# A change to a kernel

A Trainium2 kernel in raw Bass. Each change is traced through the code before it is run; then its result is given, and at the end why.

## The inputs

From the reference program:

~~~python
D_MODEL = 1024
BATCH = 1
SEQ = 256
DEPTH = 2
GRID_W = 64
CTX_LEN = 256
RET_HEADS = 4
RET_DK = 128
RET_DV = 256
RET_CHUNK = 128
RET_GAMMA_EXP0 = 5
NA_HEADS = 8
NA_DH = 64
NA_KH_MAX = 8
NA_KW = 16
FOU_GROUPS = 4
FOU_DG = 128
N_BRANCH = 3
D_FF = 2816
ROPE_BASE = 10000.0
LN_EPS = 1e-6
RET_QK_W = RET_HEADS * RET_DK
RET_V_W = RET_HEADS * RET_DV
NA_W = NA_HEADS * NA_DH
FOU_W = FOU_GROUPS * FOU_DG
SPLIT_SIZES = (RET_QK_W, RET_QK_W, RET_V_W, RET_V_W, NA_W, NA_W, NA_W, FOU_W, N_BRANCH * D_MODEL)
SPLIT_POINTS = tuple(sum(SPLIT_SIZES[:i + 1]) for i in range(len(SPLIT_SIZES) - 1))
D_IN = sum(SPLIT_SIZES)
DEEPNORM_ALPHA = (2 * DEPTH) ** 0.25
DEEPNORM_BETA = (8 * DEPTH) ** -0.25
kernel_name = 'hybrid_retention_natten_fnet_prefix_trunk'
~~~

The reference program's inputs, by name, type and shape:

~~~text
x: float32 [1, 256, 1024]
c: float32 [1, 1024]
ctx: float32 [1, 256, 1024]
c_ctx: float32 [1024]
ada_w: float32 [2, 1024, 9216]
ada_b: float32 [2, 9216]
ln_w: float32 [2, 3, 1024]
ln_b: float32 [2, 3, 1024]
ffa_w1: float32 [2, 1024, 2816]
ffa_w3: float32 [2, 1024, 2816]
ffa_w2: float32 [2, 2816, 1024]
mix_w_in: float32 [2, 1024, 8192]
ret_decay_logit: float32 [2, 2, 4]
ret_gn_w: float32 [2, 1024]
ret_gn_b: float32 [2, 1024]
ret_w_out: float32 [2, 1024, 1024]
na_rpb: float32 [2, 8, 15, 31]
na_w_out: float32 [2, 512, 1024]
fou_w_out: float32 [2, 512, 1024]
mix_w_o: float32 [2, 1024, 1024]
ffb_w1: float32 [2, 1024, 2816]
ffb_w3: float32 [2, 1024, 2816]
ffb_w2: float32 [2, 2816, 1024]
~~~

## The kernel

This version passes the check below. Parts that the changes do not touch are left out, as marked.

~~~python
import itertools
from contextlib import ExitStack
import concourse.bass as bass
from concourse import mybir
F32 = mybir.dt.float32
F32R = mybir.dt.float32r
ALU = mybir.AluOpType
ACT = mybir.ActivationFunctionType
AXX = mybir.AxisListType.X
P = 128
D = 1024
KD = D // P
SEQ = CTX = 256
TOK = SEQ + CTX
NT = TOK // P
LT = SEQ // P
DEPTH = 2
FF = 2816
KF = FF // P
# ... lines 20 to 26 left out
EPS = 1e-6
# ... lines 28 to 30 left out
RING = 4
TAIL = RING
# ... lines 33 to 77 left out
def trunk(nc, io, out):
# ... lines 79 to 81 left out
    with ctx:
        def sem(name):
            return ctx.enter_context(nc.semaphore(name))
        def sb(name, shape, dt=F32, scope=ctx):
            return scope.enter_context(nc.sbuf_tensor(name, shape, dt))
        ps = ctx.enter_context(nc.psum_tensor("ps", [P, 8, 512], F32))
        adaT = sb("adaT", [P, DEPTH, 72])
        modT = sb("modT", [P, 2, 2, KD, 2])
# ... lines 90 to 101 left out
        st = sb("st", [P, 2, 2, 12])
        mv = sb("mv", [P, 2, NT, 4])
        vmean = sb("vmean", [P, 2, RH])
        rvs = sb("rvs", [P, 36, LT])
        rve, nhalf = rvs[:, 0:4], rvs[:, 4]
# ... lines 107 to 109 left out
        x = sb("x_res", [P, NT, D])
        raw = sb("raw", [P, RING, UN])
        wh = sb("wh", [P, RING, UN], F32R)
        wl = sb("wl", [P, RING, UN], F32R)
# ... lines 114 to 121 left out
        with Scope() as s:
            lnw, lnb = sb("lnw", [P, D], scope=s), sb("lnb", [P, D], scope=s)
            tA, tB = sb("tA", [P, 2, D], scope=s), sb("tB", [P, 2, D], scope=s)
            adarow = tA[0:72, 1, 0:2 * P].rearrange("p (l c) -> p l c", l=DEPTH)
            pad = tA[0:NH * RPB_R, 0, 0:DEPTH * TAB].rearrange("p (l c) -> p l c", l=DEPTH)
        with Scope() as s:
            rv = sb("rv", [P, NT, RH * DV], scope=s)
# ... lines 129 to 132 left out
        with Scope() as s:
            nkq = sb("nkq", [P, 2, 4, TOK], scope=s)
            nv = sb("nv", [P, NT, NH * DH], scope=s)
# ... lines 136 to 143 left out
        with Scope() as mix:
# ... lines 145 to 160 left out
            with Scope() as s:
                bias = sb("bias", [P, 2, LT, SEQ], scope=s)
# ... lines 163 to 165 left out
            with Scope() as s:
                ol = sb("ol", [P, KD, TOK], F32R, scope=s)
        tab = nc.dram_tensor("rpb_table", [DEPTH, NH, RPB_R, TAB], F32).ap()
        loaded = [sem(f"loaded{i}") for i in range(RING)]
        w_rounded, w_split, unit_done = sem("w_rounded"), sem("w_split"), sem("unit_done")
        c_in, ident_in, const_in, pad_zero, pad_in, tab_in, dist_in, dft_in, adab_in = [
            sem(n) for n in ("c_in", "ident_in", "const_in", "pad_zero", "pad_in", "tab_in", "dist_in", "dft_in", "adab_in")]
        x_in, tables_set, c_sig, c_silu = [sem(n) for n in ("x_in", "tables_set", "c_sig", "c_silu")]
        lg_abs, lg_exp, lg_ready = sem("lg_abs"), sem("lg_exp"), sem("lg_ready")
        ada_loaded = [sem(f"ada_loaded{i}") for i in range(AR)]
# ... lines 176 to 183 stand in the diff
        rg_sig, rg_silu = sem("rg_sig"), sem("rg_silu")
        rope_mm, rope_done = sem("rope_mm"), sem("rope_done")
        dec_arg, dec_exp, dec_ready = sem("dec_arg"), sem("dec_exp"), sem("dec_ready")
        rv_tile, nv_tile, r_score, r_prob, r_out, r_sq, r_raw, r_var, r_vare, r_rstd, r_spread, r_taken, r_fin = [
            sem(n) for n in ("rv_tile", "nv_tile", "r_score", "r_prob", "r_out", "r_sq", "r_raw", "r_var", "r_vare", "r_rstd", "r_spread", "r_taken", "r_fin")]
        f_one, f_onec, f_two, f_hi, f_lo = [sem(n) for n in ("f_one", "f_onec", "f_two", "f_hi", "f_lo")]
        bias_in = [sem(f"bias_in{i}") for i in range(2)]
        bias_masked = sem("bias_masked")
        n_score, n_max, n_exp, n_jd, n_turn, n_turnc, n_out, n_hi, n_lo = [
# ... lines 193 to 199 stand in the diff
        def htiles(i):
            return NT if i < SUBS - 1 else LT
        def post0(i):
            return sum(tiles(j) for j in range(i))
        def pre0(i):
            return sum(htiles(j) for j in range(i))
        def both(i):
            return tiles(i) == NT
        def y_tiles(i):
            return i
        OUT_BANKS = ((6, 0, 2, 4), (6, 0, 2, 4), (2, 4, 6, 0), (6, 0, 2, 4), (6, 0), (2, 4))
        def h_bank(i, t):
            return OUT_BANKS[i - 1][t] if i else (2, 4, 6, 0)[t]
        def in_banks(i):
            return [h_bank(i, t) + j for t in range(LT) for j in range(2)]
# ... lines 215 to 239 left out
        def streams(i):
            return 2 if tiles(i) == NT else 1
# ... lines 242 to 253 left out
        def chunk_streams(s, w):
            return streams(s) if w == 2 else htiles(s) // LT
# ... lines 256 to 260 left out
        def load_bias(queue, l, h):
            for r in range(ROWS):
# ... lines 263 to 265 left out
                queue.dma_start(bias[part:part + GRID_W, h % 2, r // 2, :].rearrange("p (r c) -> p r c", r=ROWS), src)\
# ... lines 267 to 269 left out
        def _(sp):
            def unit(u, src):
                if u >= N_FIRST + RING:
                    sp.wait_ge(w_split, u - RING + 1)
                elif u >= RING:
                    sp.wait_ge(unit_done, u - RING + 1)
                s = u % RING
# ... lines 277 to 290 left out
            def rows(w, c0, n, k0=0, k1=KD):
                return w[k0 * P:k1 * P, bass.ds(c0, n)].rearrange("(k p) n -> p k n", p=P)
# ... lines 293 to 297 left out
            def ln_params(i):
# ... lines 299 to 301 left out
                elif i >= 1:
# ... lines 303 to 305 left out
            def ffn(i):
# ... lines 307 to 323 left out
                for q in range(KF * (2 if both(i) else 1)):
                    k0 = q % KF
                    unit(u + q, w2[k0 * P:(k0 + 1) * P, :].rearrange("(k p) n -> p k n", p=P))
# ... lines 327 to 375 left out
                sp.dma_start(out[0, t * P:(t + 1) * P, :], x[:, t, :]).then_inc(stored, 16)
            sp.wait_ge(stored, 16 * LT)
        @block.scalar
        def _(act):
            A = nc.scalar
            def rounded(u):
                if u >= END:
                    return
                s = u % RING
# ... lines 385 to 396 stand in the diff
                b = h_bank(i, t)
                y = ps[:, b:b + 2].rearrange("p a n -> p (a n)").rearrange("p (k n) -> p k n", k=KD)
                s = t // LT
                for k in range(KD):
# ... lines 401 to 407 stand in the diff
                sh_ = (stage_m if i % 3 == 1 else stage_f)[0]
                half, k0 = divmod(q, n)
                if q >= TAIL:
                    act.wait_ge(unit_done, u + q - TAIL + 1)
                if i % 3 == 1:
                    act.wait_ge(g_sum, 5 + 40 * (i // 3) + 5 * (k0 + 1))
                else:
                    act.wait_ge(ff_mul, 2 + ff0(i) + half_step(i, k0, half) + 1)
                A.activation(sh_[:, q % TAIL], src[:, k0, half * SEQ:(half + 1) * SEQ], ACT.Copy).then_inc(stage_hi, 1)
            def down(i, u, src, n):
                for q in range(TAIL, n * (2 if both(i) else 1)):
# ... lines 419 to 470 stand in the diff
                f, b = 2 * l * RH + h, (2 * l + 1) * RH + h
                act.wait_ge(dec_arg, RH * l + h + 1)
                if RH * l + h >= 1:
                    act.wait_ge(dec_ready, RH * l + h)
                A.activation(dec[:, h % 2, 0:2], dec[:, h % 2, 0:2], ACT.Exp)
                A.activation(dec2[:], dist[:, 2], ACT.Exp, scale=small[:, 5, f:f + 1])
                A.activation(dec[:, h % 2, 2:4], dist[:, 3], ACT.Exp, scale=small[:, 5, b:b + 1]).then_inc(dec_exp, 1)
            def retention(l):
                items, b = r_items[l], r0[l]
# ... lines 480 to 482 left out
                for t, (h, s) in enumerate(items):
# ... lines 484 to 489 left out
                    A.activation(rq2[:, t % 2], y, ACT.Square).then_inc(r_sq, 1)
                    A.copy(kq[:, h::4, s * SEQ:(s + 1) * SEQ], y).then_inc(r_raw, 1)
            def attention(l, N):
                items, b = n_items[l], n0[l]
                per = len(items) // NH
                for t in range(len(items) + 4):
                    if t < len(items):
# ... lines 497 to 500 left out
                        A.activation(prob[:, t % 3, 0:n], ps[:, SCORE_BANKS[t % 3], 0:n], ACT.Exp, bias=nmax[:, t % 3, 1:2],
                                     accum_out=nmax[:, t % 3, 2:3]).then_inc(n_exp, 1)
                    if 2 <= t < len(items) + 2:
# ... lines 504 to 507 left out
                            act.wait_ge(n_out, b + v - 1)
                        A.copy(probT[:, v % 2, 0:n], ps[:, 2 + v % 2, 0:n]).then_inc(n_turnc, 1)
                    if 0 <= t - (len(items) - RING) < RING:
                        rounded(AT["merge", l] + t - (len(items) - RING))
                    if t >= 4 and (t - 3) % (2 * per) == 0:
                        pr = (t - 3) // (2 * per) - 1
                        act.wait_ge(n_out, b + 2 * per * (pr + 1))
                        A.copy(ah[:, pr, 0:N], ps[:, 4 + pr % 2, 0:N]).then_inc(n_hi, 1)
            def mixer(l):
                i, N = 3 * l + 1, mid(l)
# ... lines 518 to 531 stand in the diff
                act.dma_start(dft_n[:], io["k_dft_n"]).then_inc(dft_in, 16)
                for p in range(4):
                    act.wait_ge(in_copied, 4 + in0[l] + max(n for n, (r, a, b) in enumerate(ret_steps(l)) if r // 2 == p) + 1)
                    if p >= 2:
                        act.wait_ge(rg_silu, 4 * l + p - 1)
                    A.activation(rp[:, p % 2].rearrange("p a n -> p (a n)").rearrange("p (a n) -> p a n", a=2)[:, :, 0:N],
                                 rgz[:, 2 * p:2 * p + 2, 0:N], ACT.Sigmoid).then_inc(rg_sig, 1)
                act.wait_ge(lg_ready, 1)
                decay(l, 0)
                u = AT["rv", l]
                for k in range(KD):
                    rounded(u + 4 + k)
                retention(l)
                u = AT["fu", l]
                for j in range(4):
                    rounded(u + 4 + j)
                for t, (gr, s) in enumerate(f_items[l]):
                    act.wait_ge(f_two, f0[l] + t + 1)
                    A.copy(fh[:, gr, s * SEQ:(s + 1) * SEQ], ps[:, 6 + t % 2, 0:SEQ]).then_inc(f_hi, 1)
# ... lines 551 to 554 left out
                for j in range(8):
                    rounded(u + 4 + j)
                u = AT["nv", l]
                for t in range(NT):
                    act.wait_ge(*((nv_tile, (NT - 1) * l + t + 1) if t < NT - 1 else (unit_done, u + 4)))
                    A.copy(nv[:, t], ps[:, t]).then_inc(nv_copied, 1)
                attention(l, N)
                for p in range(2):
                    A.copy(oh[:, 4 * p:4 * p + 4, 0:N], rgz[:, 4 * p:4 * p + 4, 0:N]).then_inc(o_hi, 1)
                u = AT["merge", l]
                def gate(v, mm, w):
                    act.wait_ge(unit_done, v + 2 * w + 1)
                    act.wait_ge(g_sum, 40 * l + 5 * mm + 2 * w + 1)
                    A.activation(sg[:, w, 0:N], ps[:, (0, 2, 5)[w], 0:N], ACT.Sigmoid).then_inc(g_sig, 1)
                for mm in range(KD):
                    v = u + 5 * mm
                    rounded(v + 4)
                    gate(v, mm, 0)
                    rounded(v + 5)
                    rounded(v + 6)
                    gate(v, mm, 1)
                    rounded(v + 7)
                    rounded(v + 8)
# ... lines 578 to 589 left out
            A.activation(c2s, c2[:], ACT.Sigmoid).then_inc(c_sig, 1)
# ... lines 591 to 608 left out
            A.activation(small[:, 0], lgt[:], ACT.Abs).then_inc(lg_abs, 1)
            act.wait_ge(lg_abs, 1)
            A.activation(small[:, 1], small[:, 0], ACT.Exp, scale=-1.0).then_inc(lg_exp, 1)
            for l in range(DEPTH):
                ffn(3 * l)
                begin(3 * l + 1, AT["ret_in", l])
                mixer(l)
                begin(3 * l + 2, AT["w13", 3 * l + 2])
                ffn(3 * l + 2)
                if 3 * l + 3 < SUBS:
                    begin(3 * l + 3, AT["w13", 3 * l + 3])
# ... lines 620 to 640 stand in the diff
                        if post and t < tiles(i - 1):
                            pool.wait_ge(post_stat, post0(i - 1) + t + 1)
                            rstd(0, t, post_rstd)
                    for t in range(LT * s, LT * s + LT):
                        if pre and t < htiles(i):
                            pool.wait_ge(pre_stat, pre0(i) + t + 1)
                            rstd(1, t, pre_rstd)
# ... lines 648 to 653 stand in the diff
                for t in range(len(r_items[l])):
                    pool.wait_ge(r_vare, r0[l] + t + 1)
                    G.tensor_tensor(rve[:, t % 4], rve[:, t % 4], nhalf, ALU.pow).then_inc(r_rstd, 1)
                for h in range(NH):
                    pool.wait_ge(bias_in[h % 2], 16 * ROWS * (l * NH // 2 + h // 2 + 1))
                    b = bias[:, h % 2].rearrange("p q (r c) -> p (q r) c", c=GRID_W)
                    G.tensor_tensor(b, b, wmask[:].unsqueeze(1).broadcast_to([P, LT * ROWS, GRID_W]), ALU.add)\
                     .then_inc(bias_masked, 1)
                norm(3 * l + 2, True, True)
                norm(3 * l + 3, True, 3 * l + 3 < SUBS)
        @block.vector
        def _(dve):
            V = nc.vector
            steps = [0]
            def link(ins):
                steps[0] += 1
                ins.then_inc(dve_step, 1)
                dve.wait_ge(dve_step, steps[0])
            def f(ap):
                return ap.bitcast(F32)
            def split(u):
# ... lines 675 to 677 left out
                s = u % RING
                V.tensor_tensor(wl[:, s, :], raw[:, s, :], f(wh[:, s, :]), ALU.subtract).then_inc(w_split, 1)
            def ada(i, n):
# ... lines 681 to 683 left out
                for st in range(chunk_streams(s, w)):
                    c = c2[:, st, kt:kt + 1]
                    if kt == 0:
                        if m:
                            dve.wait_ge(ada_mm, ada_sums(i) + (0, gate_halves(i + 1) - gate_halves(i), gate_halves(i + 1) - gate_halves(i) + 1)[n // KD])
                        ins = V.tensor_scalar(acc[:, st], araw[:, m % AR], c, None, ALU.mult)
                    else:
                        dve.wait_ge(ada_step, ada_ops[m - 1] + st + 1)
                        ins = V.scalar_tensor_tensor(out=acc[:, st], in0=araw[:, m % AR], scalar=c, in1=acc[:, st], op0=ALU.mult, op1=ALU.add)
                    ins.then_inc(ada_step, 1)
            def take_gates(i, st, banks):
                dve.wait_ge(gbias_in, 16 * (i + 1))
                for h in range(2):
                    dve.wait_ge(ada_mm, ada_sums(i) + 2 * st + h + 1)
                    w = slice(h * 512, (h + 1) * 512)
                    V.scalar_tensor_tensor(out=gateB[:, st, w], in0=ps[:, banks[h], :], scalar=float(DV), in1=gbias[:, w], op0=ALU.mult,
                                           op1=ALU.add).then_inc(gate_ready, 1)
            def take_mods(s, w, bank, scale):
                ns = htiles(s) // LT
# ... lines 703 to 705 left out
                V.scalar_tensor_tensor(out=modT[:, s % 2, w, :, 0:ns], in0=y[:, :, 0:ns], scalar=scale, in1=b, op0=ALU.mult,
                                       op1=ALU.add).then_inc(mods_ready, 1)
            def turned_mods(i, w):
                t = i + 1
                ns = htiles(t) // LT
                c = t % 3 * 3 * KD + w * KD
                dve.wait_ge(ada_mm, ada_sums(i + 1) - 1 + w)
                for st in range(ns):
                    b0 = free_bank(i, st)
                    y = ps[:, b0:b0 + 2].rearrange("p a n -> p (a n)").rearrange("p (k n) -> p k n", k=KD)
                    ins = V.tensor_reduce(modT[:, t % 2, w, :, st], y, AXX, ALU.add)
                link(ins)
                m = modT[:, t % 2, w, :, 0:ns]
                b = adaT[:, t // 3, c:c + KD].unsqueeze(2).broadcast_to([P, KD, ns])
                V.tensor_tensor(m, m, b, ALU.add).then_inc(mods_ready, 1)
            def next_mods(i, w, bank):
                dve.wait_ge(ada_mm, ada_sums(i + 1) - 1 + w)
                take_mods(i + 1, w, bank, float(DV))
            def stats(src, which, t, done):
# ... lines 725 to 731 stand in the diff
                dve.wait_ge(ln_in, 32 * i)
                if t == (LT if both(k) else 0):
                    dve.wait_ge(y_tile, y_tiles(k) + 1)
                else:
                    dve.wait_ge(unit_done, u + n * (1 + t // LT))
                dve.wait_ge(gate_ready, gate_halves(i))
                link(V.scalar_tensor_tensor(out=a, in0=ps[:, b:b + 2].rearrange("p a n -> p (a n)"),
                                            scalar=1.0 if k % 3 == 1 else 0.5, in1=gateB[:, t // LT], op0=ALU.mult, op1=ALU.mult))
                link(V.scalar_tensor_tensor(out=a, in0=x[:, t], scalar=ALPHA, in1=a, op0=ALU.mult, op1=ALU.add))
                stats(a, 0, t, post_stat)
            def front(i, t):
                a = tA[:, t % 2]
                dve.wait_ge(post_rstd, post0(i - 1) + t + 1)
                link(V.scalar_tensor_tensor(out=a, in0=a, scalar=mv[:, 0, t, 0:1], in1=lnw[:], op0=ALU.subtract, op1=ALU.mult))
                V.scalar_tensor_tensor(out=x[:, t], in0=a, scalar=mv[:, 0, t, 2:3], in1=lnb[:], op0=ALU.mult,
                                       op1=ALU.add).then_inc(x_ready, 1)
                if i < SUBS and t < htiles(i):
                    dve.wait_ge(x_ready, post0(i - 1) + t + 1)
                    stats(x[:, t], 1, t, pre_stat)
            def rest(i, t):
                dve.wait_ge(h_hi, pre0(i) + t + 1)
                V.tensor_tensor(hl[:, :, t * P:(t + 1) * P], tB[:, t % 2].rearrange("p (k n) -> p k n", k=KD),
                                f(hh[:, :, t * P:(t + 1) * P]), ALU.subtract).then_inc(h_lo, 1)
            def first_norm():
                ada(-1, 0)
                dve.wait_ge(x_in, 16 * NT)
                for t in range(NT):
# ... lines 759 to 764 stand in the diff
                dve.wait_ge(adab_copied, 1)
                for l in range(DEPTH):
                    b = adaT[:, l].rearrange("p (s w k) -> p s w k", w=3, k=KD)[:, :, 1, :]
                    ins = V.tensor_scalar(b, b, 1.0, None, ALU.add)
                link(ins)
                dve.wait_ge(unit_done, N_FIRST)
                take_mods(0, 1, 7, 1.0)
                dve.wait_ge(ada_mm, 1)
# ... lines 773 to 786 stand in the diff
                residual(i, 0)
                residual(i, 1)
# ... lines 789 to 796 stand in the diff
                sh_, sl_ = stage_m if i % 3 == 1 else stage_f
                half, k0 = divmod(q, n)
                dve.wait_ge(stage_hi, stage0(i) + q + 1)
                V.tensor_tensor(sl_[:, q % TAIL], src[:, k0, half * SEQ:(half + 1) * SEQ], f(sh_[:, q % TAIL]),
                                ALU.subtract).then_inc(stage_lo, 1)
            def down(i, u, src, n):
                for q in range(TAIL, n * (2 if both(i) else 1)):
                    split(u + q)
                    stage(i, src, n, q)
                    if both(i):
                        k0 = q - n
                        if k0 == 4:
                            residual(i + 1, 0)
                        if k0 == (6 if n == KF else 5):
                            residual(i + 1, 1)
# ... lines 812 to 818 stand in the diff
                            rest(i + 1, 1)
            def ffn(i):
                u, m = AT["w13", i], ff0(i)
                B, steps = in_banks(i), ffn_steps(i)
                n_ada, n = KD * len(chunks(i)), 0
                pace, gate_step = (FFN_ADA, 12) if i + 1 < SUBS else (LAST_ADA, 9)
                for q, (p, lo, hi) in enumerate(steps):
# ... lines 826 to 831 stand in the diff
                        if q == 0:
# ... lines 833 to 845 stand in the diff
                    dve.wait_ge(ff_gate, m + q + 1)
                    dve.wait_ge(unit_done, v + 2)
                    V.tensor_tensor(g[:, p, lo:hi], sgb, ps[:, B[2 * j + 1], lo:hi], ALU.mult).then_inc(ff_mul, 1)
                    if q == gate_step:
                        for st in range(streams(i)):
                            b0 = free_bank(i, st)
                            take_gates(i, st, (b0, b0 + 1))
                    if i + 1 < SUBS and q in (17, 22):
                        turned_mods(i, (q - 17) // 5)
# ... lines 855 to 859 left out
            def rope(l, j, k, bank):
                t = kq[:, k, 0:SEQ]
                dve.wait_ge(rope_mm, 8 * l + j + 1)
                V.tensor_tensor(rq2[:, j % 2, 0], ps[:, bank, 0:SEQ], ropeS[:], ALU.mult)
                link(V.tensor_tensor(t, t, ropeC[:], ALU.mult))
                V.tensor_tensor(t, t, rq2[:, j % 2, 0], ALU.add).then_inc(rope_done, 1)
            def dec_first(l, h):
                ff_, bb = 2 * l * RH + h, (2 * l + 1) * RH + h
                d = dec[:, h % 2, 0:2]
                link(V.tensor_scalar(d, dist[:, 0], small[:, 5, ff_:ff_ + 1], None, ALU.mult))
                V.scalar_tensor_tensor(out=d, in0=dist[:, 1], scalar=small[:, 5, bb:bb + 1], in1=d, op0=ALU.mult,
                                       op1=ALU.add).then_inc(dec_arg, 1)
# ... lines 872 to 875 left out
            def retention(l):
                items, b = r_items[l], r0[l]
                per = len(items) // RH
                def probs(t):
                    h, s = items[t]
                    if t % per == 0:
                        dve.wait_ge(dec_exp, RH * l + h + 1)
                        V.tensor_tensor(dec[:, h % 2, 2:4], dec[:, h % 2, 2:4], dec2[:], ALU.add).then_inc(dec_ready, 1)
# ... lines 884 to 889 left out
                    V.scalar_tensor_tensor(out=rp[:, t % 2, 0:n], in0=y, scalar=float(DK ** -0.5), in1=dec[:, h % 2, 0:n],
                                           op0=ALU.mult, op1=ALU.mult).then_inc(r_prob, 1)
                def variance(t):
                    dve.wait_ge(r_var, b + t + 1)
                    V.tensor_scalar(rve[:, t % 4], ps[:, 6, 0:LT], EPS, None, ALU.add).then_inc(r_vare, 1)
                def finish(t):
# ... lines 896 to 899 left out
                    for a in range(2):
                        k = 2 * h + a
                        ins = V.scalar_tensor_tensor(out=kq[:, 4 * a + h, w], in0=ps[:, 7, 0:SEQ], scalar=gnw[:, l, k:k + 1],
                                                     in1=kq[:, 4 * a + h, w], op0=ALU.mult, op1=ALU.mult)
                    ins.then_inc(r_taken, 1)
                    dve.wait_ge(r_taken, b + t + 1)
                    for a in range(2):
                        k = 2 * h + a
                        ins = V.scalar_tensor_tensor(out=rgz[:, k, w], in0=kq[:, 4 * a + h, w], scalar=gnb[:, l, k:k + 1],
                                                     in1=rgz[:, k, w], op0=ALU.add, op1=ALU.mult)
# ... lines 910 to 922 left out
            def attention(l, N):
                items, b = n_items[l], n0[l]
                per = len(items) // NH
                def invert(t):
# ... lines 927 to 929 left out
                    link(V.reciprocal(nmax[:, t % 3, 3:4], nmax[:, t % 3, 2:3]))
                    V.tensor_scalar(jd[:, t % 3], flip[:] if items[t][1] == 0 else ident[:], nmax[:, t % 3, 3:4], None,
                                    ALU.mult).then_inc(n_jd, 1)
                def maximum(t):
# ... lines 934 to 936 left out
                    if s == 0:
                        if q == 0:
                            dve.wait_ge(bias_masked, NH * l + h + 1)
                        link(V.tensor_tensor(y[:, 0:SEQ], y[:, 0:SEQ], bias[:, h % 2, q], ALU.add))
                    link(V.tensor_reduce(nmax[:, t % 3, 0:1], y[:, 0:key_n(items[t])], AXX, ALU.max))
                    V.tensor_scalar(nmax[:, t % 3, 1:2], nmax[:, t % 3, 0:1], -1.0, None, ALU.mult).then_inc(n_max, 1)
                for t in range(len(items) + 4):
# ... lines 944 to 947 left out
                    if t >= 4 and (t - 3) % (2 * per) == 0:
                        pr = (t - 3) // (2 * per) - 1
                        dve.wait_ge(n_hi, 4 * l + pr + 1)
                        V.tensor_tensor(al[:, pr, 0:N], ps[:, 4 + pr % 2, 0:N], f(ah[:, pr, 0:N]), ALU.subtract).then_inc(n_lo, 1)
                    if 0 <= t - (len(items) - RING) < RING:
                        split(AT["merge", l] + t - (len(items) - RING))
# ... lines 954 to 956 left out
            def mixer(l):
                i, N = 3 * l + 1, mid(l)
                u = AT["ret_in", l]
                B = in_banks(i)
                for n, slot in enumerate(ret_slots(l)):
                    bank = B[n % 4]
                    if slot[0] == "rope":
                        rope(l, slot[1], slot[2], bank)
                        continue
                    _, n, r, lo, hi = slot
                    if n == 0:
# ... lines 968 to 975 stand in the diff
                        rest(i, 3)
                    split(u + n + 4)
                    dst = rgz[:, r, lo:hi] if r < KD else kq[:, r - KD, lo:hi]
                    dve.wait_ge(unit_done, u + n + 1)
                    V.tensor_copy(dst, ps[:, bank, lo:hi]).then_inc(in_copied, 1)
                for p in range(4):
                    dve.wait_ge(rg_sig, 4 * l + p + 1)
                    w = rgz[:, 2 * p:2 * p + 2, 0:N]
                    V.tensor_tensor(w, w, rp[:, p % 2].rearrange("p a n -> p (a n)").rearrange("p (a n) -> p a n", a=2)[:, :, 0:N],
                                    ALU.mult).then_inc(rg_silu, 1)
# ... lines 986 to 989 left out
                for t in range(NT):
                    if t < NT - 1:
                        dve.wait_ge(rv_tile, (NT - 1) * l + t + 1)
# ... lines 993 to 996 left out
                    link(V.tensor_reduce(m, y, AXX, ALU.add))
                    link(V.tensor_scalar(m, m, 1.0 / DV, None, ALU.mult))
                    V.tensor_tensor(rv[:, t].rearrange("p (h n) -> p h n", h=RH), y,
                                    m.unsqueeze(2).broadcast_to([P, RH, DV]), ALU.subtract).then_inc(rv_copied, 1)
# ... lines 1001 to 1004 left out
                for t in range(len(f_items[l]) + 1):
# ... lines 1006 to 1010 left out
                    if t >= 1:
                        gr, s = f_items[l][t - 1]
                        dve.wait_ge(f_hi, f0[l] + t)
                        V.tensor_tensor(fl[:, gr, s * SEQ:(s + 1) * SEQ], ps[:, 6 + (t - 1) % 2, 0:SEQ],
                                        f(fh[:, gr, s * SEQ:(s + 1) * SEQ]), ALU.subtract).then_inc(f_lo, 1)
# ... lines 1016 to 1020 left out
                for j in range(4):
# ... lines 1022 to 1024 left out
                    ins = V.tensor_scalar(d[:, 0:SEQ].rearrange("p (r c) -> p r c", c=GRID_W)[:, :, ::-1],
                                          ps[:, j, 0:SEQ].rearrange("p (r c) -> p r c", c=GRID_W), DH ** -0.5, None, ALU.mult)
                    if N > SEQ:
                        ins = V.tensor_scalar(d[:, SEQ:TOK], ps[:, j, SEQ:TOK], DH ** -0.5, None, ALU.mult)
                    ins.then_inc(in_copied, 1)
                    ada(i, 4 + j)
                for st in range(streams(i)):
                    take_gates(i, st, (6 - 2 * st, 7 - 2 * st))
# ... lines 1033 to 1035 left out
                for p in range(2):
                    dve.wait_ge(o_hi, 2 * l + p + 1)
                    V.tensor_tensor(ol[:, 4 * p:4 * p + 4, 0:N], rgz[:, 4 * p:4 * p + 4, 0:N], f(oh[:, 4 * p:4 * p + 4, 0:N]),
                                    ALU.subtract).then_inc(o_lo, 1)
                dve.wait_ge(o_lo, 2 * l + 2)
                u = AT["merge", l]
                for mm in range(KD):
                    v, q = u + 5 * mm, 5 + 40 * l + 5 * mm
                    z = rgz[:, mm, 0:N]
                    def gated(w, out, bank, uu):
                        dve.wait_ge(g_sig, 3 + 24 * l + 3 * mm + w + 1)
                        dve.wait_ge(unit_done, v + uu)
                        V.tensor_tensor(out, sg[:, w, 0:N], ps[:, bank, 0:N], ALU.mult).then_inc(g_sum, 1)
# ... lines 1049 to 1053 left out
                    for n, (w, bank) in enumerate(((1, 3), (2, 4))):
# ... lines 1055 to 1061 left out
                        V.tensor_tensor(z, z, sg[:, w, 0:N], ALU.add).then_inc(g_sum, 1)
# ... lines 1063 to 1076 left out
            V.tensor_tensor(c2[:], c2[:], c2s, ALU.mult).then_inc(c_silu, 1)
# ... lines 1078 to 1080 left out
            link(V.tensor_scalar(small[:, 2], small[:, 1], 2.0, None, ALU.add))
            link(V.reciprocal(small[:, 3], small[:, 2]))
            link(V.tensor_tensor(small[:, 2], small[:, 1], small[:, 3], ALU.mult))
            link(V.tensor_tensor(small[:, 3], small[:, 2], small[:, 2], ALU.mult))
            link(V.tensor_scalar(small[:, 4], small[:, 3], 1.0 / 15, None, ALU.mult))
            for c in (13, 11, 9, 7, 5, 3):
                link(V.scalar_tensor_tensor(out=small[:, 4], in0=small[:, 4], scalar=1.0 / c, in1=small[:, 3],
                                            op0=ALU.add, op1=ALU.mult))
            link(V.tensor_scalar(small[:, 4], small[:, 4], 1.0, -2.0, ALU.add, ALU.mult))
            link(V.tensor_tensor(small[:, 4], small[:, 4], small[:, 2], ALU.mult))
            V.scalar_tensor_tensor(out=small[:, 5], in0=lgt[:], scalar=0.0, in1=small[:, 4], op0=ALU.min,
                                   op1=ALU.add).then_inc(lg_ready, 1)
# ... lines 1093 to 1101 left out
        def _(pe):
# ... lines 1103 to 1109 left out
            def form_a(u, bank, src, n, kts=KD, row=0, last=True, n0=0):
                s = u % RING
# ... lines 1112 to 1119 left out
            def first(u):
                s = u % RING
                pe.wait_ge(loaded[s], 16 * (u // RING + 1))
# ... lines 1123 to 1126 left out
            def ada_gates(i, st, banks):
                pe.wait_ge(ada_step, ada_ops[ada0(i) + KD])
                for h in range(2):
                    T.matmul(ps[:, banks[h], :], mean256[:], acc[:, st, h * 512:(h + 1) * 512], start=True, stop=True).then_inc(ada_mm, 1)
            def ada_mods(i, w, bank):
                pe.wait_ge(ada_step, ada_ops[ada0(i) + (w + (2 if i >= 0 else 1)) * KD])
                for k in range(KD):
                    for st in range(htiles(i + 1) // LT):
                        c = 2 * (w * KD + k) + st
                        ins = T.matmul(ps[:, bank, c:c + 1], acc[:, st, k * P:(k + 1) * P], mean256[:, 0:1], start=True, stop=True)
                ins.then_inc(ada_mm, 1)
            def ada_turns(i, w):
                pe.wait_ge(ada_step, ada_ops[ada0(i) + (w + 2) * KD])
                for st in range(htiles(i + 1) // LT):
                    for k in range(KD):
                        ins = T.transpose(ps[:, free_bank(i, st) + k // 4, (k % 4) * P:(k % 4 + 1) * P], acc[:, st, k * P:(k + 1) * P], ident[:])
                ins.then_inc(ada_mm, 1)
            def turn(i, t):
                b = h_bank(i, t)
                pe.wait_ge(pre_norm, pre0(i) + t + 1)
                for k in range(KD):
                    ins = T.transpose(ps[:, b + k // 4, (k % 4) * P:(k % 4 + 1) * P], tB[:, t % 2, k * P:(k + 1) * P], ident[:])
                ins.then_inc(h_turned, 1)
            def down(i, u, n):
                sh_, sl_ = stage_m if i % 3 == 1 else stage_f
                l = i // 3
                def product(q, t, first=False, last=False):
                    s, c = (u + q) % RING, t % LT * P
# ... lines 1155 to 1162 left out
                if i % 3 == 1:
                    pe.wait_ge(g_sum, 5 + 40 * l + 5 * (KD - 1) + 1)
                    pe.wait_ge(mods_ready, 2 * (i + 1) + 1)
                total = 2 * n if both(i) else n
                for q in range(total - TAIL):
                    half, k0 = divmod(q, n)
                    staged(q)
                    if q == n:
                        if i % 3 == 1:
                            pe.wait_ge(g_sum, 5 + 40 * (l + 1))
                            pe.wait_ge(mods_ready, 2 * (i + 2))
                        else:
                            pe.wait_ge(ff_mul, 2 + ff0(i) + len(ffn_steps(i)))
                    if n == KF and half:
                        if k0 == 10:
                            turn(i + 1, 0)
                        if k0 == 12:
                            turn(i + 1, 1)
                    for t in range(LT * half, LT * half + LT):
                        ins = product(q, t, first=k0 == 0, last=k0 == n - 1)
                    ins.then_inc(unit_done, 1)
                t0 = LT if both(i) else 0
                for t in range(t0, t0 + LT):
                    for q in range(total - TAIL, total):
# ... lines 1187 to 1191 left out
                        elif q == total - 1:
                            ins.then_inc(y_tile, 1)
            def ffn(i):
# ... lines 1195 to 1200 left out
                pe.wait_ge(h_lo, pre0(i) + LT)
                for q, (p, lo, hi) in enumerate(ffn_steps(i)):
                    v, j = u + 2 * q, q % 2
                    if hi == TOK and lo == 0:
                        pe.wait_ge(h_lo, pre0(i + 1))
                    pe.wait_ge(ff_mul, m + q + 1)
                    form_a(v, B[2 * j], src, hi, n0=lo)
                    if htiles(i) == NT and q in ((1, 2) if i == 0 else (3, 5)):
                        turn(i, q + 1 if i == 0 else 2 + q // 4)
                    if q == gate_step:
                        for st in range(streams(i)):
                            b0 = free_bank(i, st)
                            ada_gates(i, st, (b0, b0 + 1))
# ... lines 1214 to 1216 left out
                    if i + 1 < SUBS and q == 22:
                        pe.wait_ge(mods_ready, 2 * i + 3)
# ... lines 1219 to 1221 left out
                if i + 1 < SUBS:
                    pe.wait_ge(mods_ready, 2 * (i + 2))
                down(i, AT["w2", i], KF)
            def token_form(u, n, width_, tile_done, order, banks_free, between={}):
                kt_per = UN // width_
                def product(k, t):
                    s = (u + k) % RING
# ... lines 1229 to 1243 left out
                for t in range(NT):
                    if n == TAIL:
                        banks_free(t)
                    for k in range(n - TAIL, n):
# ... lines 1248 to 1250 left out
                        if t == NT - 1:
                            ins.then_inc(unit_done, 1)
                        elif k == n - 1:
# ... lines 1254 to 1256 left out
            def retention(l):
                items, b = r_items[l], r0[l]
                def scores(t):
# ... lines 1260 to 1262 left out
                    for j, kt in enumerate(range(NT) if s == 0 else range(LT, NT)):
# ... lines 1264 to 1267 left out
                def values(t):
# ... lines 1269 to 1272 left out
                    kts = list(range(NT) if s == 0 else range(LT, NT))
# ... lines 1274 to 1296 left out
                pe.wait_ge(rv_copied, NT * l + 1)
                scores(0)
                pe.wait_ge(rv_copied, NT * (l + 1))
# ... lines 1300 to 1317 left out
            def attention(l):
# ... lines 1319 to 1336 left out
                def values(t):
# ... lines 1338 to 1343 left out
                    kts = list(range(NT) if s == 0 else range(LT, NT))
# ... lines 1345 to 1355 left out
            def mixer(l):
# ... lines 1357 to 1364 left out
                pe.wait_ge(h_lo, pre0(i) + LT)
                for m, slot in enumerate(slots):
# ... lines 1367 to 1378 left out
                    if n == X_UNITS:
                        pe.wait_ge(h_lo, pre0(i + 1))
# ... lines 1381 to 1424 left out
                token_form(AT["nv", l], 4, 512, nv_tile, range(NT), nv_banks,
                           {1 + st: lambda st=st: ada_gates(i, st, (6 - 2 * st, 7 - 2 * st)) for st in range(streams(i))})
                pe.wait_ge(nv_copied, NT * (l + 1))
# ... lines 1428 to 1453 left out
            for u in range(RING):
# ... lines 1455 to 1459 left out
            for u in range(RING, N_FIRST):
# ... lines 1461 to 1464 left out
            pe.wait_ge(mods_ready, 2)
# ... lines 1466 to 1480 left out
    C, S = np.zeros((P, SEQ), f32), np.zeros((P, SEQ), f32)
# ... lines 1482 to 1530 left out
~~~

## The check

Each version is built for the chip and then run in the instruction-level simulator with its race detector on. The run must end, and the outputs must be finite and agree with the reference within bounds. A version can fail by a data race, a semaphore race, a deadlock, NaN or inf, wrong values, a read of memory that it has not written, or a refusal by the build. The simulator fills memory that was never written with NaN and refuses most reads of bytes that still belong to an earlier tile.

## Change 1, to the kernel above

~~~diff
--- before.py
+++ after.py
@@ -176,8 +176,8 @@
         ada_step, adab_turned, adab_copied, adab_ready = [sem(n) for n in ("ada_step", "adab_turned", "adab_copied", "adab_ready")]
         gbias_in, first_mm, ada_mm, gate_ready, mods_ready = [sem(n) for n in ("gbias_in", "first_mm", "ada_mm", "gate_ready", "mods_ready")]
         y_tile, ln_in, post_stat, post_rstd, x_ready = [sem(n) for n in ("y_tile", "ln_in", "post_stat", "post_rstd", "x_ready")]
-        pre_stat, pre_rstd, pre_norm, h_turned, h_mod, h_hi, h_lo = [
-            sem(n) for n in ("pre_stat", "pre_rstd", "pre_norm", "h_turned", "h_mod", "h_hi", "h_lo")]
+        pre_stat, pre_rstd, pre_norm, h_turned, h_mod, h_mod_odd, h_hi, h_lo = [
+            sem(n) for n in ("pre_stat", "pre_rstd", "pre_norm", "h_turned", "h_mod", "h_mod_odd", "h_hi", "h_lo")]
         ff_sig, ff_gate, ff_mul = sem("ff_sig"), sem("ff_gate"), sem("ff_mul")
         stage_hi, stage_lo = sem("stage_hi"), sem("stage_lo")
         in_copied, rv_copied, nv_copied = sem("in_copied"), sem("rv_copied"), sem("nv_copied")
@@ -193,7 +193,7 @@
             sem(n) for n in ("n_score", "n_max", "n_exp", "n_jd", "n_turn", "n_turnc", "n_out", "n_hi", "n_lo")]
         o_hi, o_lo = sem("o_hi"), sem("o_lo")
         g_sig, g_sum = sem("g_sig"), sem("g_sum")
-        dve_step, pool_step = sem("dve_step"), sem("pool_step")
+        dve_step = sem("dve_step")
         stored = sem("stored")
         def tiles(i):
             return NT if i < SUBS - 2 else LT
@@ -385,12 +385,6 @@
                 act.wait_ge(loaded[s], 16 * (u // RING + 1))
                 act.wait_ge(unit_done, u - RING + 1)
                 A.activation(wh[:, s, :], raw[:, s, :], ACT.Copy).then_inc(w_rounded, 1)
-            def normalise(i, t):
-                act.wait_ge(pre_rstd, pre0(i) + t + 1)
-                if t >= LT:
-                    act.wait_ge(h_lo, pre0(i) + t - LT + 1)
-                A.activation(tB[:, t % 2], x[:, t], ACT.Identity, scale=mv[:, 1, t, 2:3],
-                             bias=mv[:, 1, t, 3:4]).then_inc(pre_norm, 1)
             def modulate(i, t):
                 act.wait_ge(mods_ready, 2 * (i + 1))
                 act.wait_ge(h_turned, pre0(i) + t + 1)
@@ -401,7 +395,11 @@
                     ins = A.activation(tB[:, t % 2, k * P:(k + 1) * P], y[:, k], ACT.Identity, scale=modT[:, i % 2, 1, k, s:s + 1],
                                        bias=modT[:, i % 2, 0, k, s:s + 1])
                 ins.then_inc(h_mod, 1)
-                act.wait_ge(h_mod, pre0(i) + t + 1)
+                act.wait_ge(h_mod, (pre0(i) + t) // 2 + 1)
+                high(i, t)
+            def high(i, t):
+                if t % 2:
+                    act.wait_ge(h_mod_odd, (pre0(i) + t) // 2 + 1)
                 A.activation(hh[:, :, t * P:(t + 1) * P], tB[:, t % 2].rearrange("p (k n) -> p k n", k=KD),
                              ACT.Copy).then_inc(h_hi, 1)
             def stage(i, u, src, n, q):
@@ -419,52 +417,39 @@
                     rounded(u + q)
                     stage(i, u, src, n, q)
                     if n == KF and both(i):
-                        if q == n + 11:
-                            normalise(i + 1, 0)
                         if q == n + 13:
-                            normalise(i + 1, 1)
-                        if q == n + 14:
                             modulate(i + 1, 0)
-                        if q == n + 16:
-                            modulate(i + 1, 1)
+                        if q == n + 15:
+                            high(i + 1, 1)
             def begin(i, u):
                 if i and i % 3 != 2 and both(i - 1):
                     for j in range(RING):
                         rounded(u + j)
                     return
-                if i == 0:
-                    normalise(i, 0)
-                    normalise(i, 1)
-                    for j in range(RING):
-                        rounded(u + j)
-                else:
-                    for t in range(LT):
-                        normalise(i, t)
-                        for j in range(2):
-                            rounded(u + 2 * t + j)
+                for j in range(RING):
+                    rounded(u + j)
                 modulate(i, 0)
-                modulate(i, 1)
+                high(i, 1)
             def ffn(i):
                 u, m = AT["w13", i], ff0(i)
                 B, steps = in_banks(i), ffn_steps(i)
                 for q, (p, lo, hi) in enumerate(steps):
                     v, j = u + 2 * q, q % 2
                     if i == 0:
-                        if q == 0:
-                            normalise(i, 2)
-                            normalise(i, 3)
-                        if q in (1, 2):
-                            modulate(i, q + 1)
-                    elif htiles(i) == NT and q in (3, 5):
-                        normalise(i, 2 + q // 4)
+                        if q == 1:
+                            modulate(i, 2)
+                        if q == 4:
+                            high(i, 3)
+                    elif htiles(i) == NT and q == 6:
+                        high(i, 3)
                     if q >= len(steps) - TAIL:
                         stage(i, AT["w2", i], g, KF, q - (len(steps) - TAIL))
                     rounded(v + 4)
                     act.wait_ge(unit_done, v + 1)
                     act.wait_ge(ff_mul, m + q + 1)
                     A.activation(sgf[:, j, lo:hi], ps[:, B[2 * j], lo:hi], ACT.Sigmoid).then_inc(ff_sig, 1)
-                    if i and htiles(i) == NT and q in (3, 5):
-                        modulate(i, 2 + q // 4)
+                    if i and htiles(i) == NT and q == 3:
+                        modulate(i, 2)
                     rounded(v + 5)
                 down(i, AT["w2", i], g, KF)
             def decay(l, h):
@@ -518,14 +503,10 @@
                 u = AT["ret_in", l]
                 for j in range(RET[l]):
                     rounded(u + 4 + j)
-                    if j == 6:
-                        normalise(i, 2)
                     if j == 7:
                         modulate(i, 2)
-                    if j == 8:
-                        normalise(i, 3)
-                    if j == 12:
-                        modulate(i, 3)
+                    if j == 13:
+                        high(i, 3)
                 act.wait_ge(h_lo, pre0(i + 1))
                 act.dma_start(dist[:], io["k_dist"]).then_inc(dist_in, 16)
                 act.dma_start(dft_d[:], io["k_dft_d"]).then_inc(dft_in, 16)
@@ -620,21 +601,9 @@
         @block.gpsimd
         def _(pool):
             G = nc.gpsimd
-            steps = [0]
-            def link(ins):
-                steps[0] += 1
-                ins.then_inc(pool_step, 1)
-                pool.wait_ge(pool_step, steps[0])
             def rstd(which, t, done):
                 m = mv[:, which, t]
-                link(G.tensor_scalar(m[:, 1:2], m[:, 1:2], EPS, None, ALU.add))
-                ins = G.tensor_tensor(m[:, 2:3], m[:, 1:2], nhalf[:, 0:1], ALU.pow)
-                if which == 0:
-                    ins.then_inc(done, 1)
-                    return
-                link(ins)
-                link(G.tensor_tensor(m[:, 3:4], m[:, 0:1], m[:, 2:3], ALU.mult))
-                G.tensor_scalar(m[:, 3:4], m[:, 3:4], -1.0, None, ALU.mult).then_inc(done, 1)
+                G.tensor_tensor(m[:, 2:3], m[:, 1:2], nhalf[:, 0:1], ALU.pow).then_inc(done, 1)
             def norm(i, post, pre):
                 for s in range(2):
                     for t in range(LT * s, LT * s + LT):
@@ -648,6 +617,7 @@
             G.memset(pad, 0.0).then_inc(pad_zero, 1)
             G.memset(mean256[:], 1.0 / DV)
             G.memset(nhalf, -0.5).then_inc(tables_set, 1)
+            pool.wait_ge(tables_set, 1)
             norm(0, False, True)
             for l in range(DEPTH):
                 norm(3 * l + 1, True, True)
@@ -725,7 +695,23 @@
                 for k in range(2):
                     ins = V.bn_stats(st[:, which, t % 2, 6 * k:6 * k + 6], src[:, k * 512:(k + 1) * 512])
                 link(ins)
-                V.bn_aggr(mv[:, which, t, 0:2], st[:, which, t % 2, 0:12]).then_inc(done, 1)
+                link(V.bn_aggr(mv[:, which, t, 0:2], st[:, which, t % 2, 0:12]))
+                V.tensor_scalar(mv[:, which, t, 1:2], mv[:, which, t, 1:2], EPS, None, ALU.add).then_inc(done, 1)
+            def normalise(i, t):
+                dve.wait_ge(pre_rstd, pre0(i) + t + 1)
+                if t >= LT:
+                    dve.wait_ge(h_lo, pre0(i) + t - LT + 1)
+                V.tensor_scalar(tB[:, t % 2], x[:, t], mv[:, 1, t, 0:1], mv[:, 1, t, 2:3], ALU.subtract, ALU.mult).then_inc(pre_norm, 1)
+            def modulate(i, t):
+                dve.wait_ge(mods_ready, 2 * (i + 1))
+                dve.wait_ge(h_turned, pre0(i) + t + 1)
+                b = h_bank(i, t)
+                y = ps[:, b:b + 2].rearrange("p a n -> p (a n)").rearrange("p (k n) -> p k n", k=KD)
+                s = t // LT
+                for k in range(KD):
+                    ins = V.tensor_scalar(tB[:, t % 2, k * P:(k + 1) * P], y[:, k], modT[:, i % 2, 1, k, s:s + 1],
+                                          modT[:, i % 2, 0, k, s:s + 1], ALU.mult, ALU.add)
+                ins.then_inc(h_mod_odd, 1)
             def residual(i, t):
                 k, a, b = i - 1, tA[:, t % 2], OUT_BANKS[i - 1][t]
                 u, n = (AT["wo", k // 3], KD) if k % 3 == 1 else (AT["w2", k], KF)
@@ -759,6 +745,8 @@
                     stats(x[:, t], 1, t, pre_stat)
                     ada(-1, 1 + t)
                 for n in range(1 + NT, KD):
+                    if n < 1 + NT + LT:
+                        normalise(0, n - 1 - NT)
                     ada(-1, n)
                 dve.wait_ge(adab_turned, DEPTH)
                 V.tensor_copy(adaT[:].rearrange("p l r -> p (l r)"), ps[:, 6, 0:DEPTH * 72]).then_inc(adab_copied, 1)
@@ -773,14 +761,18 @@
                 take_mods(0, 0, 1, float(DV))
                 for j in range(RING):
                     split(N_FIRST + j)
+                modulate(0, 1)
                 for t in range(LT):
                     rest(0, t)
             def begin(i, u):
                 if both(i - 1):
+                    if i % 3 == 2:
+                        normalise(i, 1)
                     residual(i, 2)
                     for j in range(RING):
                         split(u + j)
                     if i % 3 == 2:
+                        modulate(i, 1)
                         for t in range(LT):
                             rest(i, t)
                     return
@@ -789,8 +781,11 @@
                 front(i, 0)
                 front(i, 1)
                 if i < SUBS:
+                    normalise(i, 0)
+                    normalise(i, 1)
                     for j in range(RING):
                         split(u + j)
+                    modulate(i, 1)
                     for t in range(LT):
                         rest(i, t)
             def stage(i, src, n, q):
@@ -812,7 +807,12 @@
                         if k0 == (8 if n == KF else 6):
                             front(i + 1, 0)
                         if k0 == (10 if n == KF else 7):
+                            normalise(i + 1, 0)
                             front(i + 1, 1)
+                        if k0 == 11:
+                            normalise(i + 1, 1)
+                        if k0 == 14:
+                            modulate(i + 1, 1)
                         if k0 == 16:
                             rest(i + 1, 0)
                         if k0 == 18:
@@ -826,6 +826,11 @@
                     v, j = u + 2 * q, q % 2
                     sgb = sgf[:, j, lo:hi]
                     if i == 0:
+                        if q == 0:
+                            normalise(i, 2)
+                            normalise(i, 3)
+                        if q == 3:
+                            modulate(i, 3)
                         if q in (4, 5):
                             rest(i, q - 2)
                     elif htiles(i) == NT:
@@ -833,13 +838,18 @@
                             residual(i, 3)
                         if q in (1, 3):
                             front(i, 2 + q // 2)
+                        if q == 2:
+                            normalise(i, 2)
                         if q == 4:
+                            normalise(i, 3)
                             rest(i, 2)
                     if q >= len(steps) - TAIL:
                         stage(i, g, KF, q - (len(steps) - TAIL))
                     split(v + 4)
                     dve.wait_ge(ff_sig, m + q + 1)
                     V.tensor_tensor(sgb, sgb, ps[:, B[2 * j], lo:hi], ALU.mult).then_inc(ff_gate, 1)
+                    if i and htiles(i) == NT and q == 5:
+                        modulate(i, 3)
                     if i and htiles(i) == NT and q == 6:
                         rest(i, 3)
                     split(v + 5)
@@ -968,8 +978,14 @@
                         residual(i, 3)
                     if n == 2:
                         front(i, 2)
+                    if n == 4:
+                        normalise(i, 2)
                     if n == 5:
                         front(i, 3)
+                    if n == 7:
+                        normalise(i, 3)
+                    if n == 12:
+                        modulate(i, 3)
                     if n == 10:
                         rest(i, 2)
                     if n == 14:
~~~

### Trace

1. Hunks in order.
- Semaphores: `h_mod_odd` added, `pool_step` removed.
- ACT: `normalise` deleted; `modulate` now waits `h_mod` at `(pre0(i)+t)//2+1`; `high(i,t)` copies `tB` to `hh`.
- ACT `down`, `begin`, `ffn`, `mixer`: even tiles call `modulate`, odd tiles call `high`.
- Pool: `rstd` becomes one `pow`; `tables_set` wait added.
- DVE `stats`: adds EPS to `mv[...,1:2]`. New DVE `normalise` (`tB`, `pre_norm`) and `modulate` (PSUM `h_bank`, `tB`, `h_mod_odd`).
- DVE `first_norm`, `begin`, `down`, `ffn`, `mixer`: calls placed.

2. Semaphore counts. `htiles` is 4 for i<5 and 2 for i=5, so every `pre0` is even: 0, 4, 8, 12, 16, 20. ACT modulates t=0 and 2: for i=1 the waits are 4//2+1=3 and 6//2+1=4, matching increments 3 and 4 of `h_mod`. DVE modulates t=1 and 3: `high` waits (4+1)//2+1=3 and (4+3)//2+1=4. The last sub has t=1: 21//2+1=11, the eleventh odd tile. Each semaphore has one incrementing engine, and `h_hi` is still incremented by ACT in order 0,1,2,3. No ambiguity.

3. Statistics chain. `link(V.bn_aggr(...))` closes the read of the variance by the EPS add, whose `.then_inc(done, 1)` lets Pool run `pow` on `m[:,1:2]`. Pool writes column 2, and DVE waits `pre_rstd` before reading it. The removed Pool links ordered dependent Pool steps; one step remains. Its other input, `nhalf`, comes from a Pool memset. The Trainium skill's GPSIMD page says consecutive Pool instructions do not act as a barrier, and `pool.wait_ge(tables_set, 1)` supplies the wait. Column 3 loses its writer and also its only printed reader.

4. Arithmetic and operands. `tensor_scalar(... subtract, mult)` gives (x−mean)·rstd, equal to the former scale and bias. `modulate` gives y·modT[1]+modT[0], as ACT did. Both pointer scalars are fp32 [P,1]. One PSUM input on VectorE, SBUF output: legal by the PSUM page's access table. All operands start at partition 0.

5. `first_norm`. With NT=4 and KD=8, n is 5, 6, 7; `normalise(0,0)` at 5, `normalise(0,1)` at 6. Pool needs only `pre_stat` 1 and 2, already issued. `modulate(0,1)` waits `mods_ready` 2, which DVE itself raises; both `take_mods` calls precede it. ACT rounds four units, then `modulate(0,0)` and `high(0,1)`. DVE splits before its `modulate`, needing only those roundings. `rest(0,0)` then sees `h_hi` 1. No cycle.

6. `ffn(0)`. DVE q=0 normalises 2 and 3; their `h_lo` waits 1 and 2 came from `rest(0,0)` and `rest(0,1)`. PE turns tile 2 at q=1 and tile 3 at q=2. ACT modulates 2 at q=1. DVE modulates 3 at q=3, after its steps 0 to 2, while PE q=2 needs only step 0's `ff_mul`. ACT `high(0,3)` at q=4 precedes the `rest(0,3)` of DVE q=5. Banks: tile 3 is in 0,1, the products in 2 to 5.

7. `ffn(2)`, `ffn(3)`. `residual(i,3)` at q=0, `front` 2 at q=1, then `normalise` 2 at q=2. Could Pool be stuck on post tile 3? It takes post 2, post 3, pre 2, and post 3 came at q=0. DVE q=4: `normalise(i,3)` after `front` at q=3, then `rest(i,2)` after ACT's q=3 `modulate`. PE turns 3 at q=5 after its first product; DVE `modulate(i,3)` follows `ff_gate` of q=5; ACT `high` is at the start of q=6; DVE `rest(i,3)` follows in q=6. For i=2 tile 3 sits in banks 4,5, products in 6,7,0,1. Closed.

8. `down` of an FFN (n=22). DVE k0=8 `front` 0, k0=10 `normalise` 0, k0=11 `normalise` 1, k0=14 `modulate` 1, k0=16 and 18 `rest`. PE turns at k0=10 and 12 before that unit's product. At k0=14 DVE waits for the k0=12 turn, which needs units through 11 finished, all split by then. `mods_ready` was raised by `turned_mods` at q=17 and 22 of the same FFN. ACT at k0=13 and 15 sits between. No mutual wait.

9. `down` of the mixer (n=8). k0=7 runs `normalise(2,0)` before `front(2,1)`. Does pre 0 in Pool need `front` 1? It needs post 0 and post 1, and `residual(...,1)` ran at k0=5. `begin(2)` then does `normalise(2,1)`, the residual, splits, `modulate(2,1)`, `rest`. PE's `mods_ready` wait of 2*(i+2) at q==n forces those increments before DVE could reach here in the passing order. The full placement of `tB` against mixer buffers is left out; `tA` of the same scope is already written at k0=5 by DVE.

10. Single-stream begin (i=5): `front` 0 and 1, both normalises, splits, `modulate(5,1)`, rests; ACT rounds, `modulate(5,0)`, `high(5,1)`. `begin(6)` is guarded by `i < SUBS`. Orders match.

11. Mixer slots. DVE: `front` 2 at n=2, `normalise` 2 at n=4, `front` 3 at n=5, `normalise` 3 at n=7, `rest` 2 at n=10, `modulate` 3 at n=12, `rest` 3 at n=14. ACT: `modulate` 2 at j=7, `high` 3 at j=13. At n=12 DVE has split through u+15 and copied 12 units; the slot of PE's turn 3 is left out, but the old ACT wait at j=12 bounded it at 16. A reach of j=13 follows because DVE has copied unit 13 before `rest(i,3)` at n=14, so `unit_done` has the u+14 that `rounded(u + 17)` waits for. Banks 4,5 against inputs in 6,7,0,1 for i=1.

12. Reuse of `tB`. Could DVE overwrite a slot ACT or PE still reads? For t>=LT the `h_lo` wait follows `rest`, which waited `h_hi`, which followed ACT's read; PE's read precedes `h_turned`. For the next sub, DVE's own earlier `rest` gives the same chain. `hh` is rewritten only after `h_mod_odd`, itself after `h_turned`, so PE's older reads stay ordered as before.

13. Weighing: no fault was met. The riskiest new access is ACT's `high` reading the odd `tB` slot written by DVE; `act.wait_ge(h_mod_odd, (pre0(i) + t) // 2 + 1)` closes it. What remains is the unseen PE turn slot in the mixer and the unseen scope layout. A pass is expected.

Verdict before the run: it passes the check (chance of passing: 87 in 100).

### Result

The version passed the check. It also gave the right result on a Trainium2 chip.

## Why change 1 passed

A near version failed with a data race:

~~~text
RaceCondition: Single-core race (core 0)
READ(rvs) without proper synchronization with prior op WRITE(rvs) which is Pool instruction #7, but this READ is only synchronized with Pool instructions through #4.
Prior Instruction I-4955 :  PL Memset out=[dt.float32@rvs_set+8:[[72, 128], [1, 2]]] mode=Const constant=3204448256  update:S[tables_set]++1
Current Instruction I-4957 :  PL TensorTensor wait:S[pre_stat]>=1 out=[dt.float32@mv_set+18:[[32, 128], [1, 1]]] in=[dt.float32@mv_set+17:[[32, 128], [1, 1]], dt.float32@rvs_set+8:[[72, 128], [1, 1]]] op=AluOpType.pow  update:S[pre_rstd]++1
~~~

From that version to this one:

~~~diff
--- before.py
+++ after.py
@@ -618,4 +618,5 @@
             G.memset(mean256[:], 1.0 / DV)
             G.memset(nhalf, -0.5).then_inc(tables_set, 1)
+            pool.wait_ge(tables_set, 1)
             norm(0, False, True)
             for l in range(DEPTH):
~~~

Rule, from the message: the checker wants a completion wait or an explicit drain between a Pool write and a later Pool read of the same bytes, even on one queue. `G.memset(nhalf, -0.5).then_inc(tables_set, 1)` writes `rvs`; the first `rstd` now reads it at once as `nhalf[:, 0:1]` in `G.tensor_tensor(..., ALU.pow)`.

The old `rstd` first ran `link(G.tensor_scalar(...))`, whose wait on `pool_step` stood between memset and `pow`. The change removes that link and moves the EPS add to DVE, so here `pool.wait_ge(tables_set, 1)` takes its place. The near version lacks only this line. Its message names the pair: Memset I-4955, Pool instruction #7, updating `tables_set`, and TensorTensor I-4957, whose only printed wait is `pre_stat`>=1 and which is covered only through #4.

The GPSIMD page describes stale reads of partitions that a different core wrote. Here both accesses start at partition 0 and cover 128 partitions, so each core would read its own bytes; that page alone does not show chip harm. The near version on a chip: not run. The passing version ran correctly there.

The moved work is ordered too: `h_mod` has one incrementer (ACT), `h_mod_odd` has one (DVE), and `high` waits on the latter for odd tiles.

The trace in hindsight. Step 3 decided it: it saw the removed links and named the added wait as the cover for `nhalf`. Step 13 ranked `high` as riskiest; the near run shows the `nhalf` read failing.

Step 12 is false in "`hh` is rewritten only after `h_mod_odd`": even tiles reach `high` from `modulate` after `act.wait_ge(h_mod, (pre0(i) + t) // 2 + 1)`. The order through `h_turned` holds for both.

Step 11 does not show that PE's turn of tile 3 comes in time for `modulate(i, 3)` at n=12. The old ACT order allowed units through u+16, while DVE at n=12 has split through u+15; the turn's slot is left out. The pass settles that no deadlock arose there. Step 9's scope placement also rests on left-out lines.

To carry over. When a linked Pool instruction is removed, check whether its wait also ordered an earlier Pool memset before the next Pool instruction that reads those bytes, since the checker demands a completion wait or an explicit drain there.
